# A change to a kernel

A Trainium2 kernel in Tile for eight cores. Each change is traced through the code before it is run; then its result is given, and at the end why.

## The inputs

From the reference program:

~~~python
D_MODEL = 1024
BATCH = 1
SEQ = 1024
DEPTH = 1
MIX_A = D_MODEL // 2
MIX_B = D_MODEL - MIX_A
CHUNK = 128
A_GROUPS = 4
A_GROUP_DIM = MIX_A // A_GROUPS
B_HEAD_DIM = 64
B_HEADS = MIX_B // B_HEAD_DIM
LORA_W = 64
LORA_A = 64
LORA_G = 160
RWKV_COLS = 3 * MIX_B + LORA_W + LORA_A + LORA_G
IN_COLS = 2 * MIX_A + RWKV_COLS
FFN_HIDDEN = ((8 * D_MODEL + 3 * 256 - 1) // (3 * 256)) * 256
ALPHA = (2 * DEPTH) ** 0.25
BETA = (8 * DEPTH) ** -0.25
LN_EPS = 1e-5
GN_EPS = 64e-5
kernel_name = "hybrid_gmlp_rwkv7_deepnorm_adaln"
_drawn_inputs = setup_float32
def setup_float32(seed: int = 0) -> dict:
    key = jax.random.key(0)
    ks = jax.random.split(key, 32)
    L, D = DEPTH, D_MODEL
    f32 = jnp.float32
    nrm = lambda k, shape, s: jax.random.normal(k, shape, f32) * s
    return {
        "x": nrm(ks[0], (BATCH, SEQ, D), 1.0),
        "c": nrm(ks[1], (BATCH, D), 1.0),
        "emb_ln_g": 1.0 + nrm(ks[2], (D,), 0.05),
        "emb_ln_b": nrm(ks[3], (D,), 0.02),
        "w_ada": nrm(ks[4], (L, D, 6 * D), 0.5 * D ** -0.5),
        "b_ada": nrm(ks[5], (L, 6 * D), 0.02),
        "w_in": nrm(ks[6], (L, D, IN_COLS), D ** -0.5),
        "mu_shift": jax.random.uniform(ks[7], (L, RWKV_COLS), f32),
        "sg_ln_g": 1.0 + nrm(ks[8], (L, MIX_A), 0.05),
        "sg_ln_b": nrm(ks[9], (L, MIX_A), 0.02),
        "w_s": nrm(ks[10], (L, A_GROUPS, CHUNK, CHUNK), CHUNK ** -0.5),
        "b_s": 1.0 + nrm(ks[11], (L, A_GROUPS, CHUNK), 0.1),
        "w0": jax.random.uniform(ks[12], (L, MIX_B), f32, -6.0, 1.0),
        "w_up": nrm(ks[13], (L, LORA_W, MIX_B), LORA_W ** -0.5),
        "a0": nrm(ks[14], (L, MIX_B), 0.1),
        "a_up": nrm(ks[15], (L, LORA_A, MIX_B), LORA_A ** -0.5),
        "g_up": nrm(ks[16], (L, LORA_G, MIX_B), LORA_G ** -0.5),
        "k_k": 0.85 + nrm(ks[17], (L, MIX_B), 0.05),
        "k_a": 1.0 + nrm(ks[18], (L, MIX_B), 0.05),
        "r_k": nrm(ks[19], (L, B_HEADS, B_HEAD_DIM), 0.1),
        "lnx_g": 1.0 + nrm(ks[20], (L, MIX_B), 0.05),
        "lnx_b": nrm(ks[21], (L, MIX_B), 0.02),
        "w_out": nrm(ks[22], (L, D, D), BETA * D ** -0.5),
        "ln1_g": 1.0 + nrm(ks[23], (L, D), 0.05),
        "ln1_b": nrm(ks[24], (L, D), 0.02),
        "w_ffn_in": nrm(ks[25], (L, D, 2 * FFN_HIDDEN), D ** -0.5),
        "w_ffn_out": nrm(ks[26], (L, FFN_HIDDEN, D), BETA * FFN_HIDDEN ** -0.5),
        "ln2_g": 1.0 + nrm(ks[27], (L, D), 0.05),
        "ln2_b": nrm(ks[28], (L, D), 0.02),
    }
def setup_float32(seed=0):
    import zlib
    import numpy as np
    out = dict(_drawn_inputs(seed))
    spreads = {}
    factors = {'emb_ln_b': 2.949,
     'b_ada': 4.681,
     'sg_ln_g': 29.054,
     'sg_ln_b': 64.0,
     'b_s': 6.948,
     'w_up': 8.0,
     'a0': 8.0,
     'a_up': 2.76,
     'k_k': 61.137,
     'k_a': 8.0,
     'r_k': 3.532,
     'lnx_g': 28.231,
     'lnx_b': 64.0,
     'ln1_b': 2.848,
     'ln2_b': 2.741}
    for name, (base, spread) in spreads.items():
        noise = np.random.default_rng([zlib.crc32(name.encode()), seed]).standard_normal(out[name].shape)
        drawn = base * np.exp(spread * noise) if base else spread * noise
        out[name] = __import__('jax').numpy.asarray(drawn.astype(out[name].dtype))
    for name, factor in factors.items():
        out[name] = (out[name] * factor).astype(out[name].dtype)
    return out
def setup_inputs():
    return {k: jnp.asarray(v).astype(jnp.bfloat16) for k, v in setup_float32(0).items()}
~~~

## The kernel

This version passes the check below. Parts that the changes do not touch are left out, as marked.

~~~python
import numpy as np
import ml_dtypes
import concourse.bass as bass
from concourse import mybir
from concourse.libnrt import ArmIdentity
from concourse.kernels.custom_comms.operand import get_peer_info
BF = mybir.dt.bfloat16
F32 = mybir.dt.float32
AF = mybir.ActivationFunctionType
OP = mybir.AluOpType
AX = mybir.AxisListType
GROUPS = [list(range(8))]
ALPHA = 2.0 ** 0.25
CDEC = float(np.exp(-0.5))
NT = 8
MM = 1024
def input_shard_spec():
    ax = ("core_a", "core_b", "hbm")
    return {
        "w_up": (None, None, ax),
        "a_up": (None, None, ax),
        "w0": (None, ax),
# ... lines 23 to 29 left out
LV = (4, 8, 16, 32, 64, 128)
def _consts():
# ... lines 32 to 44 left out
    for n in LV:
        full = (i // n == t // n) & (i % n >= n // 2) & (t % n < n // 2)
        cmp_ = full.reshape(128, 128 // n, n)[:, :, 0:n // 2].reshape(128, 64)
        m[f"x{n}"] = np.tile(cmp_, (1, 4))
# ... lines 49 to 55 left out
def kernel(tc, ins, outs):
    nc = tc.nc
    out = outs[0]
    V, S, G, T = nc.vector, nc.scalar, nc.gpsimd, nc.tensor
    coff, carr = _consts()
    NCON = carr.shape[1]
# ... lines 62 to 64 left out
    dcy_d = nc.inline_tensor(np.stack([-half * (row - 63), half * (row - 63), -half * (row - 64), -half * 64 + 0 * row], 1).astype(np.float32), name="k_decay")
# ... lines 66 to 69 left out
    big = st.enter_context(tc.sbuf_pool(name="big", bufs=1))
    phA, phB, phC, phD, phP = [ExitStack() for _ in range(5)]
    rk = phB.enter_context(tc.sbuf_pool(name="rk", bufs=1, side="right"))
    sm = big
    ps = phP.enter_context(tc.psum_pool(name="ps", bufs=3))
    def bank(name, dt=F32, tag="b0", bufs=None):
        n = 512 if dt == F32 else 1024
        if bufs is None:
            return ps.tile([128, n], dt, name=name, tag=tag)
        return ps.tile([128, n], dt, name=name, tag=tag, bufs=bufs)
    def v3(ap, f):
        return ap.rearrange("p (c f) -> p c f", f=f)
    con = rk.tile([128, NCON], BF, name="con")
    def C(n, p0=0, p1=128, c0=0, c1=128):
        j = coff[n]
        return con[p0:p1, j + c0:j + c1]
    p1 = phA.enter_context(tc.sbuf_pool(name="p1", bufs=1))
    ct = big.tile([128, 8], BF, name="ct")
    nc.sync.dma_start(out=ct[:], in_=ins["c"][0, :].rearrange("(p f) -> p f", f=8))
    wada = ins["w_ada"][0].rearrange("(p f) n -> p f n", f=8)
    wa1 = p1.tile([128, 8, 256], BF, name="wa1", tag="wa")
    nc.sync.dma_start(out=wa1[:], in_=wada[:, :, bass.ds(pid * 256, 256)])
    idn = big.tile([128, 128], BF, name="idn")
    nc.scalar.dma_start(out=idn[:], in_=con_d[:, 0:128])
    pk = p1.tile([128, 128], BF, name="pk")
    pk2 = p1.tile([128, 128], BF, name="pk2")
# ... lines 96 to 98 left out
    warm = big.tile([128, 1], F32, name="warm")
    V.memset(warm[:], 0.0)
    S.activation(warm[:], warm[:], AF.Tanh)
    xh = p1.tile([128, 8, 1024], BF, name="xh")
# ... lines 103 to 107 left out
    w3 = p1.tile([128, 8, 384], BF, name="w3")
    G.memset(w3[:, :, 320:384], 0.0)
    nc.sync.dma_start(out=w3[:, :, 192:320], in_=win[:, :, 2560:2688])
    for q in range(3):
        nc.sync.dma_start(out=w3[:, :, q * 64:(q + 1) * 64], in_=win[:, :, bass.ds(pid * 64 + 1024 + q * 512, 64)])
    nc.sync.dma_start(out=con[:], in_=con_d[:, :])
    mub = big.tile([128, 192], BF, name="mub")
    wlo = big.tile([128, 128], BF, name="wlo")
    V.memset(wlo[:], 0.0)
    w0r = big.tile([1, 128], BF, name="w0r")
# ... lines 118 to 128 left out
    hv = big.tile([128, 5, 64], BF, name="hv")
# ... lines 130 to 132 left out
    wa2 = p1.tile([128, 8, 512], BF, name="wa2", tag="wa")
    nc.sync.dma_start(out=wa2[:, :, 0:128], in_=wada[:, :, bass.ds(pid * 128 + 2048, 128)])
    nc.sync.dma_start(out=wa2[:, :, 128:256], in_=wada[:, :, bass.ds(pid * 128 + 5120, 128)])
    nc.sync.dma_start(out=wa2[:, :, 256:512], in_=wada[:, :, bass.ds(pid * 256 + 3072, 256)])
    bg = big.tile([128, 256], BF, name="bg")
    nc.sync.dma_start(out=bg[:, 0:128], in_=ins["b_ada"][0:1, bass.ds(pid * 128 + 2048, 128)].to_broadcast([128, 128]))
    nc.sync.dma_start(out=bg[:, 128:256], in_=ins["b_ada"][0:1, bass.ds(pid * 128 + 5120, 128)].to_broadcast([128, 128]))
    wuv = rk.tile([128, 8, 1024], BF, name="wuv")
    for k in range(0, 8, 4):
        nc.sync.dma_start(out=wuv[:, k:k + 4, :], in_=win[:, k:k + 4, 0:1024])
    wgd = rk.tile([128, 8, 160], BF, name="wgd")
    nc.sync.dma_start(out=wgd[:], in_=win[:, :, 2688:2848])
    ws = rk.tile([128, 4, 128], BF, name="ws")
    nc.sync.dma_start(out=ws[:], in_=ins["w_s"][0].rearrange("g t s -> t g s"))
    sgb = rk.tile([128, 2, 512], BF, name="sgb")
    nc.sync.dma_start(out=sgb[:, 0, :], in_=ins["sg_ln_g"][0:1, :].to_broadcast([128, 512]))
    nc.sync.dma_start(out=sgb[:, 1, :], in_=ins["sg_ln_b"][0:1, :].to_broadcast([128, 512]))
    gu = rk.tile([128, 2, 512], BF, name="gu")
    nc.sync.dma_start(out=gu[:, 0, :], in_=ins["g_up"][0, 0:128, :])
    nc.sync.dma_start(out=gu[0:32, 1, :], in_=ins["g_up"][0, 128:160, :])
    wout = big.tile([128, 8, 1024], BF, name="wout")
    for k in range(0, 8, 4):
        nc.sync.dma_start(out=wout[:, k:k + 4, :], in_=ins["w_out"][0, k * 128:(k + 4) * 128, :].rearrange("(k p) d -> p k d", p=128))
    lnb = big.tile([128, 4, 1024], BF, name="lnb")
    emb = rk.tile([128, 2, 1024], BF, name="emb")
# ... lines 158 to 160 left out
    def load_wfi(pool, g):
        w = min(512, 2816 - g * 512)
        t = pool.tile([128, 8, 2, w], BF, name=f"wfi{g}")
        for h in range(2):
            nc.sync.dma_start(out=t[:, :, h, :], in_=ins["w_ffn_in"][0, :, h * 2816 + g * 512:h * 2816 + g * 512 + w].rearrange("(k p) n -> p k n", p=128))
        wfi[g] = t
    ones1 = sm.tile([1, 128], BF, name="ones1")
    V.memset(ones1[:], 1.0)
    neghalf = sm.tile([128, 8], F32, name="neghalf")
    V.memset(neghalf[:], -0.5)
    mark = {}
    def after(i, prev):
        tc.add_manual_dep(i.ins, prev.ins.name, mybir.DependencyInfo(mybir.DependencyClass.NoSync, mybir.DependencyReason.DATA), reason="order")
        return i
    def rstd(dst, var, eps, n):
        V.tensor_scalar(out=dst, in0=var, scalar1=eps, scalar2=None, op0=OP.add)
        return G.tensor_tensor(out=dst, in0=dst, in1=neghalf[:, 0:n], op=OP.pow)
    th = sm.tile([128, 8], F32, name="th")
    cs = sm.tile([128, 8], BF, name="cs")
    S.activation(th[:], ct[:], AF.Tanh, scale=0.5)
    V.tensor_scalar(out=th[:], in0=th[:], scalar1=0.5, scalar2=0.5, op0=OP.mult, op1=OP.add)
    V.tensor_tensor(out=cs[:], in0=th[:], in1=ct[:], op=OP.mult)
    m1 = sm.tile([128, 2], F32, name="m1")
    m1all = sm.tile([128, 8, 2], F32, name="m1all")
    pkT = sm.tile([128, 64], F32, name="pkT")
    pkU = sm.tile([128, 23], F32, name="pkU")
# ... lines 187 to 195 left out
    hT = p1.tile([128, 8, 1025], BF, name="hT")
    G.memset(hT[:, :, 0:1], 0.0)
    bns = sm.tile([128, 8, 2, 6], F32, name="bns")
    mv = sm.tile([128, 8, 2], F32, name="mv")
    rs = sm.tile([128, 8], F32, name="rs")
    nm = sm.tile([128, 8], F32, name="nm")
# ... lines 202 to 213 left out
    Bb = p1.tile([128, 8], BF, name="Bb")
    on1 = p1.tile([128, 1], BF, name="on1")
# ... lines 216 to 219 left out
    md = sm.tile([128, 16], F32, name="md")
    Ak = sm.tile([128, 8], F32, name="Ak")
    Bk = sm.tile([128, 8], F32, name="Bk")
    G.tensor_tensor(out=md[:], in0=m1all[:].rearrange("p r b -> p (r b)"), in1=pkT[:, 0:16], op=OP.add)
    G.tensor_scalar(out=md[:, 8:16], in0=md[:, 8:16], scalar1=1.0, scalar2=None, op0=OP.add)
    G.tensor_tensor(out=Ak[:], in0=md[:, 8:16], in1=pkT[:, 48:56], op=OP.mult)
    G.tensor_tensor(out=Bk[:], in0=md[:, 8:16], in1=pkT[:, 56:64], op=OP.mult)
    G.tensor_tensor(out=Bk[:], in0=Bk[:], in1=md[:, 0:8], op=OP.add)
    wp = p1.tile([128, 8, 384], BF, name="wp")
# ... lines 229 to 235 left out
    st4 = sm.tile([128, 8, 2, 4], BF, name="st4")
    sd = sm.tile([128, 8], F32, name="sd")
    mu_ = mv[:, :, 0:1].rearrange("p c o -> p (c o)")
    def col(q):
        return st4[:, :, 0, q:q + 1].rearrange("p c o -> p (c o)")
    tc.keep_in_program_order(G.tensor_scalar(out=sd[:], in0=mv[:, :, 1:2].rearrange("p c o -> p (c o)"), scalar1=1e-5, scalar2=None, op0=OP.add))
    G.tensor_tensor(out=rs[:], in0=sd[:], in1=neghalf[:], op=OP.pow)
    G.tensor_tensor(out=nm[:], in0=mu_, in1=rs[:], op=OP.mult)
    V.tensor_scalar(out=col(0), in0=mu_, scalar1=-1.0, scalar2=None, op0=OP.mult)
    V.scalar_tensor_tensor(out=col(1), in0=mu_, scalar=-1.0, in1=col(0), op0=OP.mult, op1=OP.subtract)
    xn = rk.tile([128, 1024], BF, name="xn")
    xprev = rk.tile([128, 8, 2], F32, name="xprev")
    own = sm.tile([128, 4], F32, name="own")
# ... lines 249 to 253 left out
    G.tensor_scalar(out=own[:, 3:4], in0=own[:, 1:2], scalar1=-1.0, scalar2=None, op0=OP.mult)
    G.tensor_scalar(out=xn[:], in0=xn[:], scalar1=own[:, 0:1], scalar2=own[:, 3:4], op0=OP.mult, op1=OP.add)
    P = p1.tile([128, 8, 320], BF, name="P")
    LT = p1.tile([8, 8, 128], BF, name="LT")
    R8 = p1.tile([128, 3, 2, 2, 2], BF, name="R8")
    Rl = p1.tile([8, 384], BF, name="Rl")
    pr = bank("pr", tag="g", bufs=2)
    omu = sm.tile([128, 2], F32, name="omu")
    def pkU_load():
        ppu = bank("ppu", BF, tag="g", bufs=2)
        T.transpose(ppu[:, 0:128], pk2[:], idn[:])
        V.tensor_copy(pkU[:], ppu[:, 0:23])
        V.tensor_scalar(out=omu[:], in0=pkU[:, 21:23], scalar1=-1.0, scalar2=1.0, op0=OP.mult, op1=OP.add)
    X3 = rk.tile([128, 8, 192], BF, name="X3")
    wam = rk.tile([128, 8, 128], BF, name="wam")
    sgw = rk.tile([128, 8, 64], F32, name="sgw")
    a_ = rk.tile([128, 8, 64], BF, name="a_")
    R_, K_, V_ = X3[:, :, 0:64], X3[:, :, 64:128], X3[:, :, 128:192]
    sgh = rk.tile([128, 8, 64], BF, name="sgh")
    sgl = rk.tile([128, 8, 64], BF, name="sgl")
    hm = rk.tile([128, 2], BF, name="hm")
    dcy = rk.tile([128, 4], F32, name="dcy")
    nc.sync.dma_start(out=dcy[:], in_=dcy_d[:, :])
    V.memset(hm[:], 0.0)
    V.memset(hm[0:64, 0:1], 1.0)
    V.memset(hm[64:128, 1:2], 1.0)
    E = rk.tile([128, 3, 8, 64], BF, name="E")
    D = rk.tile([64, 8, 2], F32, name="D")
    DD = rk.tile([64, 8], F32, name="DD")
    def t512(n):
        return rk.tile([128, 8, 64], BF, name=n)
    kk, kn, kf, t1, at, bt, kt, rt, bon = [t512(n) for n in "kk kn kf t1 at bt kt rt bon".split()]
    ss = rk.tile([128, 8], F32, name="ss")
    bs = rk.tile([128, 8], F32, name="bs")
    oka = rk.tile([128, 64], BF, name="oka")
    QT = [rk.tile([128, 4, 2, 128], BF, name=f"QT{h}") for h in range(2)]
    QZ = [rk.tile([128, 2, 2, 128], BF, name=f"QZ{h}") for h in range(2)]
    AB = [rk.tile([128, 4, 2, 128], BF, name=f"AB{h}") for h in range(2)]
    AK = [rk.tile([128, 4, 2, 128], BF, name=f"AK{h}") for h in range(2)]
    TT = [rk.tile([128, 4, 128], BF, name=f"TT{h}") for h in range(2)]
    TN = [rk.tile([128, 4, 128], BF, name=f"TN{h}") for h in range(2)]
    RH = [rk.tile([128, 4, 128], BF, name=f"RH{h}") for h in range(2)]
    WU = [rk.tile([128, 4, 128], BF, name=f"WU{h}") for h in range(2)]
    MT = [rk.tile([64, 4, 64], BF, name=f"MT{h}") for h in range(2)]
    NN = [rk.tile([64, 4, 64], F32, name=f"NN{h}") for h in range(2)]
    QQ = [rk.tile([64, 4, 128], BF, name=f"QQ{h}") for h in range(2)]
# ... lines 300 to 302 left out
    def proj_a(c):
        pps[c] = bank("pp", tag=f"b{c // 4}")
        for k in range(8):
            T.matmul(pps[c][:, 0:320], hT[:, k, 1 + c * 128:1 + (c + 1) * 128], wp[:, k, 0:320], start=(k == 0), stop=False)
    def proj_b(c):
        T.matmul(pps[c][:, 0:320], LT[:, c, :], Rl[:, 0:320], start=False, stop=True)
        S.mul(P[:, c, :], pps[c][:, 0:320], rs[:, c:c + 1])
    def proj(c):
        proj_a(c)
        proj_b(c)
# ... lines 313 to 323 left out
        V.tensor_tensor(out=R8[:, :, 1], in0=prb, in1=R8[:, :, 0], op=OP.subtract)
# ... lines 325 to 328 left out
        V.tensor_tensor(out=sd[:], in0=sd[:], in1=rs[:], op=OP.mult)
        V.tensor_copy(col(2), sd[:])
        V.tensor_tensor(out=col(3), in0=sd[:], in1=col(2), op=OP.subtract)
# ... lines 332 to 339 left out
    def shift(c):
        pd = bank("pd", tag=f"b{c // 4}")
        pw = v3(bank("pw", tag=f"b{c // 4}")[:], 128)
        for d in range(2):
            o = pd[:, d * 192:(d + 1) * 192]
            T.matmul(o, C("dT"), P[:, c + d, 0:192], start=True, stop=(c + d == 0))
            if c + d > 0:
                T.matmul(o, C("eT"), P[:, c + d - 1, 0:192], start=False, stop=True)
            T.matmul(pw[:, 2 + d, :], P[:, c + d, 192:320], idn[:], start=True, stop=True)
            T.matmul(pw[:, d, :], P[:, c + d, 192:320], C("dT"), start=True, stop=(c + d == 0))
            if c + d > 0:
                T.matmul(pw[:, d, :], P[:, c + d - 1, 192:320], C("eT"), start=False, stop=True)
        S.copy(wam[:, c:c + 2, :], pw[:, 2:4, :])
        V.tensor_tensor(out=X3[:, c:c + 2, :], in0=v3(pd[:, 0:384], 192), in1=mub[:].unsqueeze(1).to_broadcast([128, 2, 192]), op=OP.mult)
        V.tensor_tensor(out=X3[:, c:c + 2, :], in0=X3[:, c:c + 2, :], in1=P[:, c:c + 2, 0:192], op=OP.add)
        V.scalar_tensor_tensor(out=wam[:, c:c + 2, :], in0=pw[:, 0:2, :], scalar=pkU[:, 20:21], in1=wam[:, c:c + 2, :], op0=OP.mult, op1=OP.add)
        S.activation(wam[0:64, c:c + 2, :], wam[0:64, c:c + 2, :], AF.Tanh)
    def lora(h):
        s = slice(h * 4, h * 4 + 4)
        pl = v3(bank("pl", tag=f"b{h}")[:], 128)
        for c in range(4):
            T.matmul(pl[:, c, :], wam[:, h * 4 + c, :], wlo[:], start=True, stop=False)
            T.matmul(pl[:, c, :], ones1[:], w0r[:], start=False, stop=True)
        S.activation(sgh[:, s, :], pl[:, :, 0:64], AF.Tanh, scale=0.5)
        S.activation(sgw[:, s, :], pl[:, :, 0:64], AF.Tanh, scale=0.5)
        S.activation(a_[:, s, :], pl[:, :, 64:128], AF.Tanh, scale=0.5)
        V.tensor_tensor(out=sgl[:, s, :], in0=sgw[:, s, :], in1=sgh[:, s, :], op=OP.subtract)
        V.tensor_scalar(out=a_[:, s, :], in0=a_[:, s, :], scalar1=0.5, scalar2=0.5, op0=OP.mult, op1=OP.add)
    def decay(h):
        s = slice(h * 4, h * 4 + 4)
        pe = bank("pex", tag=f"b{h}")
        pdd = bank("pdd", tag=f"b{h}")
        for sg, first_, last_ in ((sgh, True, False), (sgl, False, True)):
            sf = sg[:, s, :].rearrange("p c j -> p (c j)")
            T.matmul(pe[:, 0:256], C("lin"), sf, start=first_, stop=False, skip_group_check=True)
            T.matmul(pe[:, 256:512], C("lex"), sf, start=False, stop=last_, skip_group_check=True)
        for c in range(4):
            T.matmul(pdd[0:64, c * 2:c * 2 + 2], sgh[:, h * 4 + c, :], hm[:], start=True, stop=False)
            T.matmul(pdd[0:64, c * 2:c * 2 + 2], sgl[:, h * 4 + c, :], hm[:], start=False, stop=True)
        S.activation(E[:, 2, s, :], v3(pe[:, 256:512], 64), AF.Exp, scale=-half, bias=dcy[:, 2:3])
        S.activation(E[:, 1, s, :], v3(pe[:, 0:256], 64), AF.Exp, scale=half, bias=dcy[:, 1:2])
        S.activation(E[:, 0, s, :], v3(pe[:, 0:256], 64), AF.Exp, scale=-half, bias=dcy[:, 0:1])
        S.activation(D[:, s, :], v3(pdd[0:64, 0:8], 2), AF.Exp, scale=-half, bias=dcy[0:64, 3:4])
    def bc(q):
        return hv[:, q, :].unsqueeze(1).to_broadcast([128, 4, 64])
    def knorm(h):
        s = slice(h * 4, h * 4 + 4)
        if h == 0:
            V.tensor_scalar(out=oka[:], in0=hv[:, 1, :], scalar1=-1.0, scalar2=1.0, op0=OP.mult, op1=OP.add)
        V.tensor_tensor(out=kk[:, s, :], in0=K_[:, s, :], in1=bc(0), op=OP.mult)
        V.tensor_tensor(out=bt[:, s, :], in0=kk[:, s, :], in1=kk[:, s, :], op=OP.mult)
        V.tensor_reduce(out=ss[:, s], in_=bt[:, s, :], axis=AX.X, op=OP.add)
        V.tensor_scalar(out=ss[:, s], in0=ss[:, s], scalar1=1e-24, scalar2=None, op0=OP.max)
        G.tensor_tensor(out=ss[:, s], in0=ss[:, s], in1=neghalf[:, 0:4], op=OP.pow)
    def elem(h):
        s = slice(h * 4, h * 4 + 4)
        V.tensor_tensor(out=t1[:, s, :], in0=a_[:, s, :], in1=bc(1), op=OP.mult)
        V.tensor_tensor(out=t1[:, s, :], in0=t1[:, s, :], in1=oka[:].unsqueeze(1).to_broadcast([128, 4, 64]), op=OP.add)
        V.tensor_tensor(out=kf[:, s, :], in0=K_[:, s, :], in1=t1[:, s, :], op=OP.mult)
        V.tensor_tensor(out=kn[:, s, :], in0=kk[:, s, :], in1=ss[:, s].unsqueeze(2).to_broadcast([128, 4, 64]), op=OP.mult)
        V.scalar_tensor_tensor(out=at[:, s, :], in0=kn[:, s, :], scalar=-1.0, in1=E[:, 2, s, :], op0=OP.mult, op1=OP.mult)
        V.tensor_tensor(out=kk[:, s, :], in0=kn[:, s, :], in1=a_[:, s, :], op=OP.mult)
        V.tensor_tensor(out=bt[:, s, :], in0=kk[:, s, :], in1=E[:, 1, s, :], op=OP.mult)
        V.tensor_tensor(out=kt[:, s, :], in0=kf[:, s, :], in1=E[:, 1, s, :], op=OP.mult)
        V.tensor_tensor(out=rt[:, s, :], in0=R_[:, s, :], in1=E[:, 0, s, :], op=OP.mult)
        G.tensor_tensor(out=bon[:, s, :], in0=R_[:, s, :], in1=bc(4), op=OP.mult)
        G.tensor_tensor(out=bon[:, s, :], in0=bon[:, s, :], in1=kf[:, s, :], op=OP.mult)
        G.tensor_copy(RH[h][:, :, 0:64], at[:, s, :])
    def chmaj(h):
        pq = bank("pq", BF, tag=f"b{h}")[:].rearrange("p (q m t) -> p q m t", q=4, m=2)
        for q, src in enumerate([at, rt, bt, kt]):
            for m in range(2):
                c = h * 4 + 2 * m
                T.transpose(pq[:, q, m, :], src[:, c:c + 2, :].rearrange("p c j -> p (c j)"), idn[:])
        S.copy(QT[h][:, 0:2], pq[:, 0:2])
        V.tensor_copy(QT[h][:, 2:4], pq[:, 2:4])
        S.copy(QZ[h][:, :, :, 0:64], pq[:, 2:4, :, 0:64])
    def amat(h, par):
        o = 64 * par
        pb = bank("pb", tag=f"b{h}")[:].rearrange("p (m w t) -> p m w t", m=2, w=2)
        pk_ = bank("pk_", tag=f"b{h}")[:].rearrange("p (m w t) -> p m w t", m=2, w=2)
        msk = con[:, coff["mst"]:coff["mst"] + 256].rearrange("p (w t) -> p w t", w=2).unsqueeze(1).to_broadcast([128, 2, 2, 128])
        q = QT[h]
        for pX, i in ((pb, 0), (pk_, 1)):
            for m in range(2):
                T.matmul(pX[:, m, :, 64:128], q[o:o + 64, 2 + i, m, :], q[o:o + 64, 0:2, m, 64:128], start=True, stop=True)
                T.matmul(pX[:, m, :, 0:64], QZ[h][o:o + 64, i, m, :], q[o:o + 64, 0:2, m, 0:64], start=True, stop=True)
        V.tensor_tensor(out=AB[h][:, par:4:2], in0=pb, in1=msk, op=OP.mult)
        S.copy(AK[h][:, par:4:2], pk_)
        V.tensor_tensor(out=AK[h][:, par:4:2], in0=AK[h][:, par:4:2], in1=msk, op=OP.mult)
    def cbc(n, w):
        return C(n).unsqueeze(1).to_broadcast([128, w, 128])
    def inv0(h):
        V.tensor_tensor(out=TT[h][:], in0=AB[h][:, :, 0, :], in1=cbc("off2", 4), op=OP.mult)
        V.tensor_tensor(out=TT[h][:], in0=TT[h][:], in1=idn[:].unsqueeze(1).to_broadcast([128, 4, 128]), op=OP.add)
        pt2 = v3(bank("pt2", BF, tag=f"b{h}")[:, 0:512], 128)
        for c in range(4):
            T.transpose(pt2[:, c, :], TT[h][:, c, :], idn[:])
        S.copy(TN[h][:], pt2)
    def pav(h):
        pv = v3(bank("pav", tag=f"b{h}")[:, 0:256], 64)
        for c in range(4):
            T.matmul(pv[:, c, :], AK[h][:, c, 0, :], V_[:, h * 4 + c, :], start=True, stop=True)
        S.copy(RH[h][:, :, 64:128], pv)
    def first(ap, n):
        return ap.rearrange("p c (b f) -> p (c b) f", f=n)[:, :, 0:n // 2]
    def second(ap, n):
        return ap.rearrange("p c (b f) -> p (c b) f", f=n)[:, :, n // 2:n]
    def c1(t, c, n, lo):
        v = t[:, c, :].rearrange("p (b f) -> p b f", f=n)
        return v[:, :, 0:n // 2] if lo else v[:, :, n // 2:n]
    XXs = [[None] * 6, [None] * 6]
    def xx_new(h, li):
        XXs[h][li] = rk.tile([128, 4, 128], BF, name=f"XX{h}", tag=f"XX{h}", bufs=3)
        V.memset(XXs[h][li][:], 0.0)
    pxs = [None]
    def inv_x(h, li):
        n = LV[li]
        if li == 0:
            xx_new(h, 0)
        px = bank("px", tag=f"b{h}")
        for c in range(4):
            mm = T.matmul(px[:, c * 64:(c + 1) * 64], AB[h][:, c, 0, :], c1(TN[h], c, n, True), start=True, stop=True)
        if h == 0:
            after(T.matmul(px[:, 256:512], idn[:], con[:, 0:256], start=True, stop=True), mm)
            pxs[0] = px
        mark[f"xx{li}"] = V.tensor_tensor(out=first(XXs[h][li][:], n), in0=v3(px[:, 0:256], n // 2), in1=v3(C(f"x{n}", c1=256), n // 2), op=OP.mult)
        if li < 5:
            xx_new(h, li + 1)
    def inv_t(h, li):
        n = LV[li]
        last = li == 5
        xx = XXs[h][li]
        pn = bank("pn", tag=f"b{h}")
        if not last:
            T.matmul(pn[:, 0:256], idn[:], first(TN[h][:], n), start=True, stop=False, skip_group_check=True)
        T.matmul(pn[:, 256:512], idn[:], second(TT[h][:], n), start=last, stop=False, skip_group_check=True)
        if not last:
            for c in range(4):
                T.matmul(pn[:, c * 64:(c + 1) * 64], TT[h][:, c, :], c1(xx, c, n, True), start=False, stop=False, skip_group_check=True)
        for c in range(4):
            mm = T.matmul(pn[:, 256 + c * 64:256 + (c + 1) * 64], xx[:, c, :], c1(TT[h], c, n, False), start=False, stop=(c == 3), skip_group_check=True)
        if h == 0:
            after(T.matmul(pxs[0][:, 256:512], idn[:], con[:, 0:256], start=True, stop=True), mm)
        if not last:
            mark["tn"] = S.copy(first(TN[h][:], n), v3(pn[:, 0:256], n // 2))
        S.copy(second(TT[h][:], n), v3(pn[:, 256:512], n // 2))
    py = [None, None]
    def wu(h):
        pw = bank("pwu", tag=f"b{h}")
        for c in range(4):
            T.matmul(pw[:, c * 128:(c + 1) * 128], TT[h][:, c, :], RH[h][:, c, :], start=True, stop=True)
        (S.copy if h else V.tensor_copy)(WU[h][:], v3(pw[:], 128))
    def mnq(h):
        pM = bank("pM", tag=f"b{h}")
        for c in range(4):
            o = pM[0:64, c * 64:(c + 1) * 64]
            T.matmul(o, WU[h][:, c, 0:64], bt[:, h * 4 + c, :], start=True, stop=False)
            T.matmul(o, idn[0:64, 0:64], idn[0:64, 0:64], start=False, stop=True)
        for c in range(4):
            o = pM[0:64, 256 + c * 64:256 + (c + 1) * 64]
            T.matmul(o, bt[:, h * 4 + c, :], WU[h][:, c, 64:128], start=True, stop=False)
            T.matmul(o, kt[:, h * 4 + c, :], V_[:, h * 4 + c, :], start=False, stop=True)
        S.copy(MT[h][:], v3(pM[0:64, 0:256], 64))
        V.tensor_tensor(out=NN[h][:], in0=v3(pM[0:64, 256:512], 64), in1=DD[:, h * 4:h * 4 + 4].unsqueeze(2).to_broadcast([64, 4, 64]), op=OP.mult)
        pQ = bank("pQ", tag=f"b{h}")
        for c in range(4):
            o = pQ[0:64, c * 128:(c + 1) * 128]
            T.matmul(o, WU[h][:, c, 0:64], AB[h][:, c, 1, :], start=True, stop=False)
            T.matmul(o, rt[:, h * 4 + c, :], idn[:], start=False, stop=True)
        S.copy(QQ[h][:], v3(pQ[0:64, :], 128))
    def ybar(h):
        py[h] = bank(f"py{h}", tag=f"b{h}")
        for c in range(4):
            o = py[h][:, c * 64:(c + 1) * 64]
            T.matmul(o, AB[h][:, c, 1, :], WU[h][:, c, 64:128], start=(c == 0), stop=False, skip_group_check=True)
            T.matmul(o, AK[h][:, c, 1, :], V_[:, h * 4 + c, :], start=False, stop=False, skip_group_check=True)
    Sb = rk.tile([64, 8, 64], BF, name="Sb")
    yst = rk.tile([128, 8, 6], F32, name="yst")
    ymv = rk.tile([128, 8, 2], F32, name="ymv")
    yr = rk.tile([128, 8], F32, name="yr")
    ysend = big.tile([128, 8, 64], BF, name="ysend")
    yrecv = big.tile([128, 8, 64], BF, name="yrecv")
    def scan(h):
        for c in range(h * 4, h * 4 + 4):
            o = py[h][:, (c % 4) * 64:(c % 4 + 1) * 64]
            if c == 0:
                V.tensor_copy(Sb[:, 1, :], NN[0][:, 0, :])
                continue
            if c < NT - 1:
                pS = bank("pS", tag=f"b{h}")
                T.matmul(pS[0:64, 0:64], MT[h][:, c % 4, :], Sb[:, c, :], start=True, stop=True)
                V.scalar_tensor_tensor(out=Sb[:, c + 1, :], in0=pS[0:64, 0:64], scalar=DD[:, c:c + 1], in1=NN[h][:, c % 4, :], op0=OP.mult, op1=OP.add)
            mark["scan"] = T.matmul(o, QQ[h][:, c % 4, :], Sb[:, c, :], start=False, stop=(c % 4 == 3), skip_group_check=True)
            if h:
                V.bn_stats(yst[:, c, :], o)
                V.bn_aggr(ymv[:, c, :], yst[:, c, :])
                if c == 6:
                    rstd(yr[:, 4:7], ymv[:, 4:7, 1:2].rearrange("p c o -> p (c o)"), 64e-5, 3)
    def ynorm(h):
        s = slice(h * 4, h * 4 + 4)
        if h == 0:
            for c in range(4):
                V.bn_stats(yst[:, c, :], py[h][:, c * 64:(c + 1) * 64])
            for c in range(4):
                V.bn_aggr(ymv[:, c, :], yst[:, c, :])
            rstd(yr[:, s], ymv[:, s, 1:2].rearrange("p c o -> p (c o)"), 64e-5, 4)
        else:
            rstd(yr[:, 7:8], ymv[:, 7, 1:2], 64e-5, 1)
        V.tensor_tensor(out=ysend[:, s, :], in0=v3(py[h][:, 0:256], 64), in1=ymv[:, s, 0:1].to_broadcast([128, 4, 64]), op=OP.subtract)
        V.tensor_tensor(out=ysend[:, s, :], in0=ysend[:, s, :], in1=bc(2), op=OP.mult)
        V.tensor_tensor(out=ysend[:, s, :], in0=ysend[:, s, :], in1=yr[:, s].unsqueeze(2).to_broadcast([128, 4, 64]), op=OP.mult)
        V.tensor_tensor(out=ysend[:, s, :], in0=ysend[:, s, :], in1=bon[:, s, :], op=OP.add)
    def bonus(h):
        s = slice(h * 4, h * 4 + 4)
        V.tensor_reduce(out=bs[:, s], in_=bon[:, s, :], axis=AX.X, op=OP.add)
        G.tensor_tensor(out=bon[:, s, :], in0=V_[:, s, :], in1=bs[:, s].unsqueeze(2).to_broadcast([128, 4, 64]), op=OP.mult)
        mark["bon"] = G.tensor_tensor(out=bon[:, s, :], in0=bon[:, s, :], in1=bc(3), op=OP.add)
    csb = p1.tile([128, 8, 128], BF, name="csb")
    tc.keep_in_program_order(G.tensor_copy(csb[:], cs[:].unsqueeze(2).to_broadcast([128, 8, 128])))
    m2 = big.tile([128, 258], BF, name="m2")
    m2all = big.tile([128, 8, 258], BF, name="m2all")
    A2 = sm.tile([128, 8], F32, name="A2")
    B2 = sm.tile([128, 8], F32, name="B2")
    md2 = sm.tile([128, 16], F32, name="md2")
    def mod2a():
        pg = bank("pg", tag="g", bufs=2)
        for f in range(8):
            T.matmul(pg[:, 0:256], csb[:, f, :], wa2[:, f, 0:256], start=(f == 0), stop=(f == 7))
        for b in range(2):
            for f in range(8):
                T.matmul(pg[:, 256 + b:257 + b], wa2[:, f, 256 + b * 128:256 + (b + 1) * 128], cs[:, f:f + 1], start=(f == 0), stop=(f == 7))
        V.tensor_tensor(out=m2[:, 0:256], in0=pg[:, 0:256], in1=bg[:], op=OP.add)
        V.tensor_copy(m2[:, 256:258], pg[:, 256:258])
        with tc.collective(replica_groups=GROUPS, shared_outs=[m2all[:]], sems=1) as cc:
            (r1,) = cc.sems
            inc = cc.remote_dma_broadcast_einops(m2all[:], m2[:], remote_sem=r1, repeat="R p f -> S p R f")
            cc.wait_inc(r1, inc, acquire=[m2all[:]])
    def mod2b():
        tc.keep_in_program_order(V.tensor_tensor(out=md2[:].rearrange("p (r b) -> p r b", b=2), in0=m2all[:, :, 256:258], in1=pkT[:, 24:40].rearrange("p (r b) -> p r b", b=2), op=OP.add))
        V.scalar_tensor_tensor(out=A2[:], in0=md2[:, 8:16], scalar=1.0, in1=pkU[:, 0:8], op0=OP.add, op1=OP.mult)
        V.scalar_tensor_tensor(out=B2[:], in0=md2[:, 8:16], scalar=1.0, in1=pkU[:, 8:16], op0=OP.add, op1=OP.mult)
        V.tensor_tensor(out=B2[:], in0=B2[:], in1=md2[:, 0:8], op=OP.add)
    hown = rk.tile([128, 8, 129], BF, name="hown")
    yT = big.tile([128, 8, 128], BF, name="yT")
    yab = big.tile([128, 2, 512], BF, name="yab")
    gt_ = big.tile([128, 512], BF, name="gt_")
    ax = big.tile([128, 1024], BF, name="ax")
    u = rk.tile([128, 512], BF, name="u")
    v = rk.tile([128, 512], F32, name="v")
    vn = rk.tile([128, 512], BF, name="vn")
    wst = rk.tile([128, 4, 128], BF, name="wst")
    gs = rk.tile([128, 2, 128], BF, name="gs")
    vst = sm.tile([128, 6], F32, name="vst")
    vmv = sm.tile([128, 2], F32, name="vmv")
    vr = sm.tile([128, 1], F32, name="vr")
    pv_ = sm.tile([128, 4], F32, name="pv_")
    pto = [None]
    xp2 = rk.tile([128, 8], F32, name="xp2")
    onf = rk.tile([128, 128], F32, name="onf")
    G.memset(onf[:], 1.0 / 1024)
    def own_t():
        pto[0] = v3(bank("pto", BF, tag="g", bufs=2)[:], 128)
        for k in range(8):
            T.transpose(pto[0][:, k, :], xn[:, k * 128:(k + 1) * 128], idn[:])
    def own_e():
        for k in range(8):
            if k % 2:
                S.activation(hown[:, k, 1:129], pto[0][:, k, :], AF.Identity, scale=Ak[:, k:k + 1], bias=Bk[:, k:k + 1])
            else:
                V.tensor_scalar(out=hown[:, k, 1:129], in0=pto[0][:, k, :], scalar1=Ak[:, k:k + 1], scalar2=Bk[:, k:k + 1], op0=OP.mult, op1=OP.add)
    def own_p():
        G.tensor_tensor(out=xprev[:, :, 1:2], in0=xprev[:, :, 0:1], in1=xprev[:, :, 0:1], op=OP.mult)
        pp = bank("ppv", tag="g", bufs=2)
        T.matmul(pp[:, 0:16], onf[:], xprev[:].rearrange("p k b -> p (k b)"), start=True, stop=True)
        V.tensor_reduce(out=pv_[:, 0:2], in_=pp[:, 0:16].rearrange("p (k b) -> p b k", b=2), axis=AX.X, op=OP.add)
        V.tensor_tensor(out=pv_[:, 2:3], in0=pv_[:, 0:1], in1=pv_[:, 0:1], op=OP.mult)
        V.tensor_tensor(out=pv_[:, 2:3], in0=pv_[:, 1:2], in1=pv_[:, 2:3], op=OP.subtract)
        V.tensor_scalar(out=pv_[:, 2:3], in0=pv_[:, 2:3], scalar1=0.0, scalar2=None, op0=OP.max)
        rstd(pv_[:, 3:4], pv_[:, 2:3], 1e-5, 1)
        V.tensor_scalar(out=xp2[:], in0=xprev[:, :, 0:1].rearrange("p k b -> p (k b)"), scalar1=pv_[:, 0:1], scalar2=pv_[:, 3:4], op0=OP.subtract, op1=OP.mult)
        V.tensor_tensor(out=xp2[:], in0=xp2[:], in1=Ak[:], op=OP.mult)
        V.tensor_tensor(out=xp2[:], in0=xp2[:], in1=Bk[:], op=OP.add)
        V.tensor_scalar(out=hown[:, :, 0:1].rearrange("p k o -> p (k o)"), in0=xp2[:], scalar1=own[:, 2:3], scalar2=None, op0=OP.mult)
    def residual():
        after(V.tensor_tensor(out=xn[:], in0=xn[:], in1=emb[:, 0, :], op=OP.mult), mark["xx4"])
        after(V.tensor_tensor(out=xn[:], in0=xn[:], in1=emb[:, 1, :], op=OP.add), mark["xx5"])
        after(S.mul(ax[:], xn[:], ALPHA), mark["tn"])
    pus = [None, None]
    def guv(j, k0):
        if k0 == 0:
            pus[j] = bank("pu", tag="g", bufs=2)
        for k in range(k0, k0 + 4):
            T.matmul(pus[j][:], hown[:, k, 1:129], wuv[:, k, j * 512:(j + 1) * 512], start=(k == 0), stop=(k == 7))
        if k0 == 4:
            S.activation((u, v)[j][:], pus[j][:], AF.Gelu_apprx_tanh)
    def gv():
        V.bn_stats(vst[:], v[:])
        V.bn_aggr(vmv[:], vst[:])
        mark["vr"] = rstd(vr[:], vmv[:, 1:2], 1e-5, 1)
        V.tensor_scalar(out=vn[:], in0=v[:], scalar1=vmv[:, 0:1], scalar2=vr[:], op0=OP.subtract, op1=OP.mult)
        V.tensor_tensor(out=vn[:], in0=vn[:], in1=sgb[:, 0, :], op=OP.mult)
        V.tensor_tensor(out=vn[:], in0=vn[:], in1=sgb[:, 1, :], op=OP.add)
    def gws():
        pws = v3(bank("pws", BF, tag="g", bufs=2)[:, 0:512], 128)
        for g in range(4):
            T.transpose(pws[:, g, :], ws[:, g, :], idn[:])
        V.tensor_tensor(out=wst[:], in0=pws, in1=cbc("min", 4), op=OP.mult)
    def gsp():
        psg = bank("psg", tag="g", bufs=2)
        for g in range(4):
            T.matmul(psg[:, g * 128:(g + 1) * 128], wst[:, g, :], vn[:, g * 128:(g + 1) * 128], start=True, stop=True)
        for g in range(4):
            V.scalar_tensor_tensor(out=yab[:, 0, g * 128:(g + 1) * 128], in0=psg[:, g * 128:(g + 1) * 128], scalar=pkU[:, 16 + g:17 + g], in1=u[:, g * 128:(g + 1) * 128], op0=OP.add, op1=OP.mult)
    def gate1(j, c0, w):
        pgd = bank(f"pgd{j}", tag="g", bufs=2)
        for k in range(8):
            T.matmul(pgd[0:w, 0:129], wgd[:, k, c0:c0 + w], hown[:, k, :], start=(k == 0), stop=(k == 7))
        gdm = rk.tile([128, 128], F32, name=f"gdm{j}")
        V.tensor_scalar(out=gdm[0:w, :], in0=pgd[0:w, 1:129], scalar1=omu[0:w, j:j + 1], scalar2=None, op0=OP.mult)
        V.scalar_tensor_tensor(out=gdm[0:w, :], in0=pgd[0:w, 0:128], scalar=pkU[0:w, 21 + j:22 + j], in1=gdm[0:w, :], op0=OP.mult, op1=OP.add)
        mark["gate"] = S.activation(gdm[0:w, :], gdm[0:w, :], AF.Tanh, scale=0.5)
        V.tensor_scalar(out=gs[0:w, j, :], in0=gdm[0:w, :], scalar1=0.5, scalar2=0.5, op0=OP.mult, op1=OP.add)
    def gate2():
        pgg = bank("pgg", tag="g", bufs=2)
        T.matmul(pgg[:], gs[:, 0, :], gu[:, 0, :], start=True, stop=False)
        T.matmul(pgg[:], gs[0:32, 1, :], gu[0:32, 1, :], start=False, stop=True)
        S.copy(gt_[:], pgg[:])
    def wscale(k0, k1):
        for k in range(k0, k1):
            i = G.tensor_tensor(out=v3(wout[:, k, :], 128), in0=v3(wout[:, k, :], 128), in1=m2all[:, :, 0:128], op=OP.mult)
            after(i, mark["bon"] if k < 4 else mark["vr"])
    jl = big.tile([128, 128], BF, name="jl")
    V.memset(jl[:], 0.0)
    def keep_warm(n, after):
        V.tensor_copy(jl[:, 0:1], after if after is None else after.rearrange("p a b -> p (a b)")[:, 0:1])
        jb = bank("jb")
        for _ in range(n):
            T.matmul(jb[:], jl[:], lnb[:, 0, 0:512], start=True, stop=True)
# ... lines 679 to 694 left out
    inv0(0)
    proj(6)
    proj(7)
    shift(4)
    shift(6)
    pav(0)
    for li in range(3):
        inv_x(0, li)
        inv_t(0, li)
    knorm(1)
    lora(1)
    decay(1)
    mod2a()
    for li in range(3, 6):
        inv_x(0, li)
        inv_t(0, li)
    V.tensor_tensor(out=DD[:, 0:7], in0=D[:, 0:7, 1:2].rearrange("p c o -> p (c o)"), in1=D[:, 1:8, 0:1].rearrange("p c o -> p (c o)"), op=OP.mult)
    V.memset(DD[:, 7:8], 0.0)
    elem(1)
    chmaj(1)
    amat(1, 0)
    amat(1, 1)
    inv0(1)
    phA.close()
    pC = phC.enter_context(tc.sbuf_pool(name="pC", bufs=1))
    for g in range(4):
        load_wfi(pC, g)
    wu(0)
    for li in range(3):
        inv_x(1, li)
        inv_t(1, li)
    mnq(0)
    ybar(0)
    for li in range(3, 6):
        inv_x(1, li)
        inv_t(1, li)
    scan(0)
    pav(1)
    bonus(0)
    bonus(1)
    ynorm(0)
    wu(1)
    mnq(1)
    ybar(1)
    scan(1)
    ynorm(1)
    own_t()
    own_e()
    guv(1, 0)
    guv(1, 4)
    gws()
# ... lines 746 to 753 left out
    wscale(0, 8)
    after(S.activation(warm[:], warm[:], AF.Silu), mark["gate"])
    mod2b()
    pz = [bank(f"pz{j}", tag="g", bufs=2) for j in range(2)]
    pyT = v3(bank("pyT", BF)[:, 0:512], 128)
    for k in range(4):
        T.transpose(pyT[:, k, :], yab[:, 0, k * 128:(k + 1) * 128], idn[:])
    S.copy(yT[:, 0:4, :], pyT)
    for j in range(2):
        after(T.matmul(pz[j][:], idn[:], ax[:, j * 512:(j + 1) * 512], start=True, stop=False), mark["scan"])
        for k in range(4):
            T.matmul(pz[j][:], yT[:, k, :], wout[:, k, j * 512:(j + 1) * 512], start=False, stop=False)
    keep_warm(6, ymv[:, 4:8, :])
    with tc.collective(replica_groups=GROUPS, shared_outs=[yrecv[:]], sems=1) as cc:
        (r1,) = cc.sems
        inc = cc.remote_dma_broadcast_einops(yrecv[:], ysend[:], remote_sem=r1, rearrange="R p S f -> S p R f")
        cc.wait_inc(r1, inc, acquire=[yrecv[:]])
    phB.close()
    p2 = phD.enter_context(tc.sbuf_pool(name="p2", bufs=1, side="right"))
    load_wfi(p2, 4)
    load_wfi(p2, 5)
    wfo = p2.tile([128, 22, 1024], BF, name="wfo")
    for k in range(0, 22, 2):
        nc.sync.dma_start(out=wfo[:, k:k + 2, :], in_=ins["w_ffn_out"][0, k * 128:(k + 2) * 128, :].rearrange("(k p) d -> p k d", p=128))
    zst = big.tile([128, 2, 6], F32, name="zst")
    zmv = big.tile([128, 2], F32, name="zmv")
    zr = big.tile([128, 1], F32, name="zr")
    zn = big.tile([128, 1], F32, name="zn")
    zh = p2.tile([128, 1024], BF, name="zh")
    h2 = p2.tile([128, 8, 128], BF, name="h2")
# ... lines 784 to 811 left out
    def pin(i):
        tc.keep_in_program_order(i)
    act = p2.tile([128, 22, 128], BF, name="act")
    oall = p2.tile([128, 8, 1024], BF, name="oall")
    tc.keep_in_program_order(G.memset(oall[:], 0.0))
    ob = [p2.tile([128, 512], BF, name=f"ob{j}") for j in range(2)]
    zt = [p2.tile([128, 512], (F32, BF)[j], name=f"zt{j}") for j in range(2)]
    if True:
        for j0 in range(0, 22, 4):
# ... lines 821 to 831 left out
            sg_ = p2.tile([128, 4, 128], BF, name="sg_", bufs=2)
# ... lines 833 to 852 left out
    NP = 4
# ... lines 854 to 881 left out
~~~

## The check

Each version is built for the chip and then run in the instruction-level simulator with its race detector on. The run must end, and the outputs must be finite and agree with the reference within bounds. A version can fail by a data race, a semaphore race, a deadlock, NaN or inf, wrong values, a read of memory that it has not written, or a refusal by the build. The simulator fills memory that was never written with NaN and refuses most reads of bytes that still belong to an earlier tile. Tile gives a tile its slot at its first write; tiles of one tag take their slots in the order in which the code first writes them, while other ready work may be reordered; a deadlock over slots is found when the kernel is built.

## Change 1, to the kernel above

~~~diff
--- before.py
+++ after.py
@@ -111,6 +111,8 @@
     for q in range(3):
         nc.sync.dma_start(out=w3[:, :, q * 64:(q + 1) * 64], in_=win[:, :, bass.ds(pid * 64 + 1024 + q * 512, 64)])
     nc.sync.dma_start(out=con[:], in_=con_d[:, :])
+    dcy = rk.tile([128, 4], F32, name="dcy")
+    nc.sync.dma_start(out=dcy[:], in_=dcy_d[:, :])
     mub = big.tile([128, 192], BF, name="mub")
     wlo = big.tile([128, 128], BF, name="wlo")
     V.memset(wlo[:], 0.0)
@@ -134,7 +136,8 @@
     nc.sync.dma_start(out=wa2[:, :, 0:128], in_=wada[:, :, bass.ds(pid * 128 + 2048, 128)])
     nc.sync.dma_start(out=wa2[:, :, 128:256], in_=wada[:, :, bass.ds(pid * 128 + 5120, 128)])
     nc.sync.dma_start(out=wa2[:, :, 256:512], in_=wada[:, :, bass.ds(pid * 256 + 3072, 256)])
-    bg = big.tile([128, 256], BF, name="bg")
+    bg = big.tile([128, 258], BF, name="bg")
+    G.memset(bg[:, 256:258], 0.0)
     nc.sync.dma_start(out=bg[:, 0:128], in_=ins["b_ada"][0:1, bass.ds(pid * 128 + 2048, 128)].to_broadcast([128, 128]))
     nc.sync.dma_start(out=bg[:, 128:256], in_=ins["b_ada"][0:1, bass.ds(pid * 128 + 5120, 128)].to_broadcast([128, 128]))
     wuv = rk.tile([128, 8, 1024], BF, name="wuv")
@@ -272,8 +275,6 @@
     sgh = rk.tile([128, 8, 64], BF, name="sgh")
     sgl = rk.tile([128, 8, 64], BF, name="sgl")
     hm = rk.tile([128, 2], BF, name="hm")
-    dcy = rk.tile([128, 4], F32, name="dcy")
-    nc.sync.dma_start(out=dcy[:], in_=dcy_d[:, :])
     V.memset(hm[:], 0.0)
     V.memset(hm[0:64, 0:1], 1.0)
     V.memset(hm[64:128, 1:2], 1.0)
@@ -434,7 +435,7 @@
         V.tensor_tensor(out=TT[h][:], in0=TT[h][:], in1=idn[:].unsqueeze(1).to_broadcast([128, 4, 128]), op=OP.add)
         pt2 = v3(bank("pt2", BF, tag=f"b{h}")[:, 0:512], 128)
         for c in range(4):
-            T.transpose(pt2[:, c, :], TT[h][:, c, :], idn[:])
+            mark["pt2"] = T.transpose(pt2[:, c, :], TT[h][:, c, :], idn[:])
         S.copy(TN[h][:], pt2)
     def pav(h):
         pv = v3(bank("pav", tag=f"b{h}")[:, 0:256], 64)
@@ -448,28 +449,24 @@
     def c1(t, c, n, lo):
         v = t[:, c, :].rearrange("p (b f) -> p b f", f=n)
         return v[:, :, 0:n // 2] if lo else v[:, :, n // 2:n]
-    XXs = [[None] * 6, [None] * 6]
-    def xx_new(h, li):
-        XXs[h][li] = rk.tile([128, 4, 128], BF, name=f"XX{h}", tag=f"XX{h}", bufs=3)
-        V.memset(XXs[h][li][:], 0.0)
+    XX = [rk.tile([128, 4, 128], BF, name=f"XX{li}") for li in range(6)]
+    for li in range(6):
+        G.memset(XX[li][:], 0.0)
     pxs = [None]
     def inv_x(h, li):
         n = LV[li]
-        if li == 0:
-            xx_new(h, 0)
         px = bank("px", tag=f"b{h}")
         for c in range(4):
             mm = T.matmul(px[:, c * 64:(c + 1) * 64], AB[h][:, c, 0, :], c1(TN[h], c, n, True), start=True, stop=True)
-        if h == 0:
+        mark[f"px{li}"] = mm
+        if h == 0 or li > 2:
             after(T.matmul(px[:, 256:512], idn[:], con[:, 0:256], start=True, stop=True), mm)
             pxs[0] = px
-        mark[f"xx{li}"] = V.tensor_tensor(out=first(XXs[h][li][:], n), in0=v3(px[:, 0:256], n // 2), in1=v3(C(f"x{n}", c1=256), n // 2), op=OP.mult)
-        if li < 5:
-            xx_new(h, li + 1)
+        mark[f"xx{li}"] = V.tensor_tensor(out=first(XX[li][:], n), in0=v3(px[:, 0:256], n // 2), in1=v3(C(f"x{n}", c1=256), n // 2), op=OP.mult)
     def inv_t(h, li):
         n = LV[li]
         last = li == 5
-        xx = XXs[h][li]
+        xx = XX[li]
         pn = bank("pn", tag=f"b{h}")
         if not last:
             T.matmul(pn[:, 0:256], idn[:], first(TN[h][:], n), start=True, stop=False, skip_group_check=True)
@@ -479,22 +476,26 @@
                 T.matmul(pn[:, c * 64:(c + 1) * 64], TT[h][:, c, :], c1(xx, c, n, True), start=False, stop=False, skip_group_check=True)
         for c in range(4):
             mm = T.matmul(pn[:, 256 + c * 64:256 + (c + 1) * 64], xx[:, c, :], c1(TT[h], c, n, False), start=False, stop=(c == 3), skip_group_check=True)
-        if h == 0:
+        if h == 0 or li > 2:
             after(T.matmul(pxs[0][:, 256:512], idn[:], con[:, 0:256], start=True, stop=True), mm)
         if not last:
-            mark["tn"] = S.copy(first(TN[h][:], n), v3(pn[:, 0:256], n // 2))
+            mark[f"tn{li}"] = S.copy(first(TN[h][:], n), v3(pn[:, 0:256], n // 2))
         S.copy(second(TT[h][:], n), v3(pn[:, 256:512], n // 2))
     py = [None, None]
     def wu(h):
         pw = bank("pwu", tag=f"b{h}")
         for c in range(4):
-            T.matmul(pw[:, c * 128:(c + 1) * 128], TT[h][:, c, :], RH[h][:, c, :], start=True, stop=True)
+            i = T.matmul(pw[:, c * 128:(c + 1) * 128], TT[h][:, c, :], RH[h][:, c, :], start=True, stop=True)
+            if h == 0:
+                after(i, mark["pt2"])
         (S.copy if h else V.tensor_copy)(WU[h][:], v3(pw[:], 128))
     def mnq(h):
         pM = bank("pM", tag=f"b{h}")
         for c in range(4):
             o = pM[0:64, c * 64:(c + 1) * 64]
-            T.matmul(o, WU[h][:, c, 0:64], bt[:, h * 4 + c, :], start=True, stop=False)
+            i = T.matmul(o, WU[h][:, c, 0:64], bt[:, h * 4 + c, :], start=True, stop=False)
+            if h == 0:
+                after(i, mark["px0"])
             T.matmul(o, idn[0:64, 0:64], idn[0:64, 0:64], start=False, stop=True)
         for c in range(4):
             o = pM[0:64, 256 + c * 64:256 + (c + 1) * 64]
@@ -534,8 +535,8 @@
             if h:
                 V.bn_stats(yst[:, c, :], o)
                 V.bn_aggr(ymv[:, c, :], yst[:, c, :])
-                if c == 6:
-                    rstd(yr[:, 4:7], ymv[:, 4:7, 1:2].rearrange("p c o -> p (c o)"), 64e-5, 3)
+                if c == 5:
+                    rstd(yr[:, 4:6], ymv[:, 4:6, 1:2].rearrange("p c o -> p (c o)"), 64e-5, 2)
     def ynorm(h):
         s = slice(h * 4, h * 4 + 4)
         if h == 0:
@@ -545,7 +546,7 @@
                 V.bn_aggr(ymv[:, c, :], yst[:, c, :])
             rstd(yr[:, s], ymv[:, s, 1:2].rearrange("p c o -> p (c o)"), 64e-5, 4)
         else:
-            rstd(yr[:, 7:8], ymv[:, 7, 1:2], 64e-5, 1)
+            rstd(yr[:, 6:8], ymv[:, 6:8, 1:2].rearrange("p c o -> p (c o)"), 64e-5, 2)
         V.tensor_tensor(out=ysend[:, s, :], in0=v3(py[h][:, 0:256], 64), in1=ymv[:, s, 0:1].to_broadcast([128, 4, 64]), op=OP.subtract)
         V.tensor_tensor(out=ysend[:, s, :], in0=ysend[:, s, :], in1=bc(2), op=OP.mult)
         V.tensor_tensor(out=ysend[:, s, :], in0=ysend[:, s, :], in1=yr[:, s].unsqueeze(2).to_broadcast([128, 4, 64]), op=OP.mult)
@@ -569,8 +570,8 @@
         for b in range(2):
             for f in range(8):
                 T.matmul(pg[:, 256 + b:257 + b], wa2[:, f, 256 + b * 128:256 + (b + 1) * 128], cs[:, f:f + 1], start=(f == 0), stop=(f == 7))
-        V.tensor_tensor(out=m2[:, 0:256], in0=pg[:, 0:256], in1=bg[:], op=OP.add)
-        V.tensor_copy(m2[:, 256:258], pg[:, 256:258])
+        with tc.high_priority():
+            V.tensor_tensor(out=m2[:], in0=pg[:, 0:258], in1=bg[:], op=OP.add)
         with tc.collective(replica_groups=GROUPS, shared_outs=[m2all[:]], sems=1) as cc:
             (r1,) = cc.sems
             inc = cc.remote_dma_broadcast_einops(m2all[:], m2[:], remote_sem=r1, repeat="R p f -> S p R f")
@@ -604,10 +605,7 @@
             T.transpose(pto[0][:, k, :], xn[:, k * 128:(k + 1) * 128], idn[:])
     def own_e():
         for k in range(8):
-            if k % 2:
-                S.activation(hown[:, k, 1:129], pto[0][:, k, :], AF.Identity, scale=Ak[:, k:k + 1], bias=Bk[:, k:k + 1])
-            else:
-                V.tensor_scalar(out=hown[:, k, 1:129], in0=pto[0][:, k, :], scalar1=Ak[:, k:k + 1], scalar2=Bk[:, k:k + 1], op0=OP.mult, op1=OP.add)
+            G.tensor_scalar(out=hown[:, k, 1:129], in0=pto[0][:, k, :], scalar1=Ak[:, k:k + 1], scalar2=Bk[:, k:k + 1], op0=OP.mult, op1=OP.add)
     def own_p():
         G.tensor_tensor(out=xprev[:, :, 1:2], in0=xprev[:, :, 0:1], in1=xprev[:, :, 0:1], op=OP.mult)
         pp = bank("ppv", tag="g", bufs=2)
@@ -622,9 +620,9 @@
         V.tensor_tensor(out=xp2[:], in0=xp2[:], in1=Bk[:], op=OP.add)
         V.tensor_scalar(out=hown[:, :, 0:1].rearrange("p k o -> p (k o)"), in0=xp2[:], scalar1=own[:, 2:3], scalar2=None, op0=OP.mult)
     def residual():
-        after(V.tensor_tensor(out=xn[:], in0=xn[:], in1=emb[:, 0, :], op=OP.mult), mark["xx4"])
-        after(V.tensor_tensor(out=xn[:], in0=xn[:], in1=emb[:, 1, :], op=OP.add), mark["xx5"])
-        after(S.mul(ax[:], xn[:], ALPHA), mark["tn"])
+        after(V.tensor_tensor(out=xn[:], in0=xn[:], in1=emb[:, 0, :], op=OP.mult), mark["xx1"])
+        after(V.tensor_tensor(out=xn[:], in0=xn[:], in1=emb[:, 1, :], op=OP.add), mark["xx2"])
+        after(S.mul(ax[:], xn[:], ALPHA), mark["tn3"])
     pus = [None, None]
     def guv(j, k0):
         if k0 == 0:
@@ -695,8 +693,11 @@
     inv0(0)
     proj(6)
     proj(7)
+    own_t()
+    own_e()
     shift(4)
     shift(6)
+    mod2a()
     pav(0)
     for li in range(3):
         inv_x(0, li)
@@ -704,7 +705,6 @@
     knorm(1)
     lora(1)
     decay(1)
-    mod2a()
     for li in range(3, 6):
         inv_x(0, li)
         inv_t(0, li)
@@ -715,6 +715,7 @@
     amat(1, 0)
     amat(1, 1)
     inv0(1)
+    pav(1)
     phA.close()
     pC = phC.enter_context(tc.sbuf_pool(name="pC", bufs=1))
     for g in range(4):
@@ -729,7 +730,6 @@
         inv_x(1, li)
         inv_t(1, li)
     scan(0)
-    pav(1)
     bonus(0)
     bonus(1)
     ynorm(0)
@@ -738,8 +738,6 @@
     ybar(1)
     scan(1)
     ynorm(1)
-    own_t()
-    own_e()
     guv(1, 0)
     guv(1, 4)
     gws()
@@ -760,10 +758,10 @@
         T.transpose(pyT[:, k, :], yab[:, 0, k * 128:(k + 1) * 128], idn[:])
     S.copy(yT[:, 0:4, :], pyT)
     for j in range(2):
-        after(T.matmul(pz[j][:], idn[:], ax[:, j * 512:(j + 1) * 512], start=True, stop=False), mark["scan"])
+        T.matmul(pz[j][:], idn[:], ax[:, j * 512:(j + 1) * 512], start=True, stop=False)
         for k in range(4):
             T.matmul(pz[j][:], yT[:, k, :], wout[:, k, j * 512:(j + 1) * 512], start=False, stop=False)
-    keep_warm(6, ymv[:, 4:8, :])
+    keep_warm(10, ymv[:, 7:8, :])
     with tc.collective(replica_groups=GROUPS, shared_outs=[yrecv[:]], sems=1) as cc:
         (r1,) = cc.sems
         inc = cc.remote_dma_broadcast_einops(yrecv[:], ysend[:], remote_sem=r1, rearrange="R p S f -> S p R f")
~~~

### Trace

1. Hunks in order.
 - `dcy` tile and its DMA move up beside `con`: pool `rk`, sync queue.
 - `bg` widens from 256 to 258 columns, with a GpSimd memset of 256:258.
 - The old `dcy` lines are removed.
 - `inv0` records `mark["pt2"]`.
 - `XXs`/`xx_new` (tags XX0 and XX1, 3 slots each) become six fixed tiles `XX[0..5]`, zeroed once by GpSimd and shared by both halves. `inv_x` records `px{li}` and adds filler matmuls for `h == 0 or li > 2`.
 - `inv_t` gets the same filler rule, and the mark becomes `tn{li}`.
 - `wu(0)` and `mnq(0)` gain order edges.
 - The rstd split in `scan`/`ynorm` changes from 3+1 to 2+2.
 - `mod2a` does one add over 258 columns at high priority.
 - `own_e` moves all eight operations to GpSimd.
 - `residual` uses new marks.
 - `own_t`, `own_e`, `mod2a` and `pav(1)` are called earlier.
 - The `pz` edge to `mark["scan"]` is dropped, and `keep_warm` goes to 10.

2. `dcy`: `rk` is open from the start and `dcy_d` is built before it. The first printed reader is `decay`, with `bias=dcy[:, 2:3]` and similar operands, which depends on the DMA through the tile. One definition remains, so the name is unambiguous. Closed by `nc.sync.dma_start(out=dcy[:], in_=dcy_d[:, :])` standing earlier.

3. `bg` and `m2`: the two DMAs write columns 0:128 and 128:256, and the memset writes 256:258. All 258 are written before `V.tensor_tensor(out=m2[:], in0=pg[:, 0:258], in1=bg[:], op=OP.add)`. Columns 256 and 257 of `pg` come from the `b` loop (`256 + b:257 + b`, b=0,1), so the result there is value plus 0, as the removed copy gave. The add has one PSUM input and one SBUF input on the Vector engine, which is legal. Is `csb` there when `mod2a` is called earlier? `csb` is allocated and filled in the function body before the call list, and `phA.close()` still follows `mod2a`, so `csb` and `wa2` are live. Closed.

4. `XX` sizes: each tile is 4*128*2 = 1024 bytes per partition. Six new tiles take 6144 bytes, and the two removed tags of three slots took 2*3*1024 = 6144 bytes. Growth in `rk` is zero. `bg` grows by 4 bytes before padding.

5. Is reuse of `XX[li]` by h=1 sound without a fresh memset? For a given li, n = LV[li] is the same in both halves, so `first(XX[li][:], n)` covers the same columns. For n=4 it is columns 0,1 of each 4; for n=128 it is columns 0..63. The second halves keep the zeros from `G.memset(XX[li][:], 0.0)`. The h=1 write at li must come after the h=0 reads in `inv_t(0, li)`; those are accesses to one tile, and the dependency tracking on that tile orders them. Trips li=0, 3 and 5 all give the same column sets across h. Closed by both halves using `LV[li]`.

6. Filler for h=1: at li=3, `inv_x(1,3)` makes `px` in tag b1, writes columns 256:512 and sets `pxs[0]`. `inv_t(1,3)` then allocates `pn` and writes filler into `pxs[0][:, 256:512]`. Tag b1 has 3 slots by `bufs=3`, so `px` and `pn` are live together in two of them, and the next `px` can use the third. At li=0..2 with h=1 no filler is issued, so the stale `pxs[0]` from h=0 is not touched. Filler writes columns 256:512 with `start=True`, which clears bits over the bank; the Vector read of 0:256 reads data, and the Trainium skill's PSUM page says the clear affects bits and not data. The real `px` matmuls each have `start=True, stop=True` and precede the filler by `after`. Closed.

7. Marks: `wu(0)` uses `mark["pt2"]`, last set by `inv0(1)`, which is called before `wu(0)`. `mnq(0)` uses `mark["px0"]`, last set by `inv_x(1,0)`, traced before `mnq(0)`. Each edge points back to an earlier instruction, with no forward edge. `mark["tn3"]` exists since li=3 is not last. The placement of `residual()` is in omitted lines. In the printed order, li=0..3 of h=0 set `xx1`, `xx2` and `tn3`; whether the call comes after them is not shown.

8. rstd: `scan(1)` visits c=4..7, and at c=5 `ymv` 4 and 5 are written, giving `yr[:, 4:6]`. `ynorm(1)` then gives `yr[:, 6:8]` from `ymv` 6 and 7, both written by the end of the scan. All four columns are filled before `yr[:, s]` is read. Closed.

9. `pav(1)` earlier: it reads `AK[1]` from `amat(1, 0)` and `amat(1, 1)` and `V_` from `shift`, both earlier. It writes `RH[1][:, :, 64:128]`, read by `wu(1)` later. Closed.

10. `own_e`: the new line is `G.tensor_scalar(out=hown[:, k, 1:129], in0=pto[0][:, k, :], scalar1=Ak[:, k:k + 1], scalar2=Bk[:, k:k + 1], ...)`. `G` is `nc.gpsimd`. What memory is `pto[0]`? `own_t` sets `pto[0] = v3(bank("pto", BF, tag="g", bufs=2)[:], 128)`, and `bank` returns `ps.tile(...)`, where `ps` is `tc.psum_pool(name="ps", bufs=3)`. The operand is PSUM, with no copy to SBUF between.

11. Does anything redirect it? The engine is named explicitly, not through an engine-agnostic call. The Trainium skill's PSUM page states that GpSimd has no PSUM read or write port and that the verifier refuses such an operand ("GPSIMD Instructions cannot access PSUM"). The removed lines ran the same read on Scalar for odd k and on Vector for even k, both of which may read PSUM. All eight trips, k=0..7, now carry the illegal operand. The call `own_e()` is unconditional, after `proj(7)`.

12. Remaining places: the `pz` transposes and matmuls lose an order-only edge; their data dependencies on `ax`, `yT` and `wout` remain through tiles. `keep_warm(10, ymv[:, 7:8, :])` reads a [128,1,2] slice, rearranged to 2 columns with column 0 taken, so the shape is valid. `own_t` earlier needs `xn`, whose normalisation is written in the body before; `ax` is written later by `residual`, after the read of `xn`.

13. Weighing: the steps on `XX`, `bg`, the marks and the statistics close, subject to the unprinted position of `residual()`. The GpSimd read of a PSUM bank is certain on every schedule and is met at build time, before any simulated run. The forecast is that the build refuses the kernel at `own_e`.

Verdict before the run: the build refuses it (chance of passing: 2 in 100).

### Result

The version was refused by the build.

~~~text
ValueError: I-802 (InstTensorScalarPtr): ins[0], tensor 'pto_793', is in PSUM, which the Pool engine (nc.gpsimd) cannot read or write, and the compiler refuses it. Issue this instruction on nc.vector or nc.scalar, or give it a tensor in SBUF
~~~

## Trying a fix

Steps 10 and 11 found this fault. The message's `pto_793` is the bank that `own_t` fills, and `ins[0]` is `in0=pto[0][:, k, :]` of the `G.tensor_scalar` in `own_e`. The reader must be Vector or Scalar. The former split needs no staging tile in SBUF; no other printed GpSimd operand lies in PSUM.

~~~diff
--- before.py
+++ after.py
@@ -606,5 +606,8 @@
     def own_e():
         for k in range(8):
-            G.tensor_scalar(out=hown[:, k, 1:129], in0=pto[0][:, k, :], scalar1=Ak[:, k:k + 1], scalar2=Bk[:, k:k + 1], op0=OP.mult, op1=OP.add)
+            if k % 2:
+                S.activation(hown[:, k, 1:129], pto[0][:, k, :], AF.Identity, scale=Ak[:, k:k + 1], bias=Bk[:, k:k + 1])
+            else:
+                V.tensor_scalar(out=hown[:, k, 1:129], in0=pto[0][:, k, :], scalar1=Ak[:, k:k + 1], scalar2=Bk[:, k:k + 1], op0=OP.mult, op1=OP.add)
     def own_p():
         G.tensor_tensor(out=xprev[:, :, 1:2], in0=xprev[:, :, 0:1], in1=xprev[:, :, 0:1], op=OP.mult)
~~~

Scalar takes odd k and Vector even k, and both may read PSUM, so the refusal goes. The two tiles `pto` and `pg` fit the two slots of tag g, and `XX` adds no space. The risks are what the early stop may have hidden: the priority block in `mod2a`, the filler in tag b1 from li=3 on, and a left-out line that still reads `mark["tn"]`. None of them shows a fault in the printed code, so a pass is likely. Chance of passing: 82 in 100.

The patched version passed the check.

The run confirms that the refusal is gone and that no other fault stops the version under the check; the patched version was not run on a chip. The patch cures the fault, but gives up one part of the change: the eight scale-and-bias operations no longer run on GpSimd. A copy to SBUF by Vector or Scalar ahead of the Pool line would keep that part. No run tested the other hunks singly.

## Why change 1 failed

The rule is stated by the message and by the Trainium skill's PSUM page alike: GpSimd can neither read nor write PSUM. The check looks at one instruction, so no order of events matters. Before the change, `own_e` read the bank with `S.activation` for odd k and `V.tensor_scalar` for even k, and both engines may read PSUM.

On a chip. The build refuses this version, so no program exists and nothing reaches a chip.

The trace in hindsight. The forecast of a refusal was right. Steps 10 and 11 decided it. Step 12 is false in "the `pz` transposes and matmuls lose an order-only edge": only `T.matmul(pz[j][:], idn[:], ax[...], start=True, stop=False)` carried the edge to `mark["scan"]`; the transposes into `pyT` had none. The sums in step 4 hold. Step 7 left the place of `residual()` to omitted lines. The refusal does not settle that. The patched version passed with the same marks, so they are set when `residual()` reads them; the shared `XX` tiles of step 5 passed the check with it.

To carry over. When a change moves an instruction to `nc.gpsimd`, trace every operand back to the pool that allocated it, through helpers such as `bank`; an operand in a PSUM pool is refused.
